# A change to a kernel

A Trainium2 kernel in raw Bass. Each change is traced through the code before it is run; then its result is given, and at the end why.

## The inputs

From the reference program:

~~~python
D_MODEL = 1024
BATCH = 1
SEQ = 512
DEPTH = 1
GRID_W = 64
HEAD_DIM = 64
N_HEADS_DIL = 8
N_HEADS_NA = 8
WIDTH_DIL = N_HEADS_DIL * HEAD_DIM
WIDTH_NA = N_HEADS_NA * HEAD_DIM
DIL_PATTERNS = ((128, 1), (512, 4), (2048, 16))
QUERY_BLOCK = 64
NA_ROWS_MAX = 8
NA_COLS = 16
T5_BUCKETS = 32
T5_MAX_DISTANCE = 1024
D_FF = 2816
CONV_WIDTH = 3
RMS_EPS = 1e-6
IN_SPLITS = (WIDTH_DIL, WIDTH_DIL, WIDTH_DIL, WIDTH_NA, WIDTH_NA, WIDTH_NA, D_MODEL, D_MODEL)
IN_COLS = sum(IN_SPLITS)
DEPTH_2 = 2
CTX_LEN = 256
N_BRANCH = 3
BRANCH_W = 1024
Q_BLOCK = 128
EPS = 1e-6
ROPE_BASE = 10000.0
NEG_INF = -1e30
MLA_HEADS = 8
MLA_NOPE = 64
MLA_ROPE = 32
MLA_V = 128
MLA_Q_RANK = 384
MLA_KV_RANK = 256
DIFF_HEADS = 8
DIFF_HD = 64
DIFF_V = 2 * DIFF_HD
SWA_HEADS = 16
SWA_KV_HEADS = 4
SWA_GROUP = SWA_HEADS // SWA_KV_HEADS
SWA_HD = 64
WINDOW = 128
D_IN = sum(IN_SPLITS_2)
_drawn_inputs = setup_inputs
def setup_inputs(seed=0):
    out = dict(first_inputs(seed))
    for name, value in second_inputs(seed + 1).items():
        if name != "x":
            out[name + "_2"] = value
    return out
def setup_inputs(seed=0):
    import zlib
    import numpy as np
    out = dict(_drawn_inputs(seed))
    spreads = {}
    factors = {'g_mix': 8.0,
     'g_ffn': 3.898,
     'conv_b': 8.0,
     'g_final': 2.714,
     'b_mod_2': 5.188,
     'norm_g_2': 5.635,
     'mla_q_norm_2': 8.0,
     'mla_kv_norm_2': 8.0,
     'diff_lq1_2': 2.911,
     'diff_lk1_2': 8.0,
     'diff_lk2_2': 6.283,
     'diff_subln_2': 8.0,
     'swa_sink_2': 8.0,
     'final_norm_2': 2.865}
    for name, (base, spread) in spreads.items():
        noise = np.random.default_rng([zlib.crc32(name.encode()), seed]).standard_normal(out[name].shape)
        drawn = base * np.exp(spread * noise) if base else spread * noise
        out[name] = __import__('jax').numpy.asarray(drawn.astype(out[name].dtype))
    for name, factor in factors.items():
        out[name] = (out[name] * factor).astype(out[name].dtype)
    return out
~~~

## The kernel

This version passes the check below. Parts that the changes do not touch are left out, as marked.

~~~python
import math
from itertools import islice
from contextlib import ExitStack
import numpy as np
import concourse.bass as bass
from concourse import mybir
F32 = mybir.dt.float32
F32R = mybir.dt.float32r
ACT = mybir.ActivationFunctionType
ALU = mybir.AluOpType
AXX = mybir.AxisListType.X
D = 1024
NK = D // 128
# ... lines 14 to 71 left out
class Stage:
    def __init__(self, kind, **kw):
        self.kind = kind
        self.p = kw
        self.base = {}
    def __getitem__(self, key):
        return self.p.get(key)
    def at(self, base):
        self.base = dict(base)
        return self
def plan():
    st = [Stage("setup"), Stage("mod"), Stage("norm", what="h1", nk=8, size=D, ctx=False)]
    units = dict(n=4, nh=3, subs=1, cq=False, first=True, unroll=1)
    st += [Stage("units", name="dil", nn=5, items=8, chunks=8, **units), Stage("units", name="na", nn=4, items=8, chunks=8, **units)]
    st += [Stage("merge", name="mix", subs=2, ctx=False), Stage("out", name="first", ctx=False)]
    st += [Stage("norm", what="h2", nk=8, size=D, ctx=False), Stage("up"), Stage("down")]
    st += [Stage("norm", what="gfinal", nk=8, size=D, ctx=False)]
    for l in range(2):
# ... lines 90 to 92 left out
        if cq:
            st += [Stage("ctxload")]
        st += [Stage("norm", what="layer", nk=8, size=D, ctx=True, l=l)]
        st += [Stage("pre", **com)]
        st += [Stage("norm", what="qn", nk=3, size=384, ctx=cq, l=l), Stage("norm", what="kvn", nk=2, size=256, ctx=True, l=l)]
        st += [Stage("units", name="mla", n=8, nh=1, nn=1, subs=1, items=ni, chunks=nc, unroll=2, **com)]
        st += [Stage("merge", name="merge", r=0, subs=1, ctx=cq, l=l)]
        st += [Stage("units", name="diff", n=8, nh=4, nn=0, subs=1, items=2 * ni, chunks=nc, unroll=1, **com)]
        st += [Stage("merge", name="merge", r=1, subs=1, ctx=cq, l=l)]
        st += [Stage("swapre", **com)]
        st += [Stage("units", name="swa", n=8, nh=2, nn=0, subs=2, items=ni, chunks=nc, unroll=1, **com)]
        st += [Stage("merge", name="merge", r=2, subs=1, ctx=cq, l=l)]
        if cq:
            st += [Stage("ctxload")]
        st += [Stage("out", name="layer", ctx=cq, l=l)]
    st += [Stage("norm", what="final", nk=8, size=D, ctx=False), Stage("store")]
# ... lines 109 to 112 left out
    keys = ("h n square square_mm rstd scaled high x_t mm_ev rope_in rope_mm roped q_mm k_mm kv_ev vt_in vt_mm v_ev z_ev tanh scores maxed exped normed "
            "pt_act pt_dve transposed o_done o_sq o_ss o_rs y bias merged up_ev gelu out_ev ctx_in").split()
# ... lines 115 to 117 left out
    for i, s in enumerate(st):
        s.base = dict(now)
# ... lines 120 to 125 left out
        elif k == "units":
            n, subs = s["n"], s["subs"]
            add(s, h=n * s["nh"], n=n * s["nn"], scores=n * subs * s["items"], maxed=n * subs * s["items"],
# ... lines 129 to 135 left out
            if s["name"] == "diff":
# ... lines 137 to 139 left out
        elif k == "merge":
            if s["subs"] == 2 or s["r"] == 2:
                s.p["h_end"] = now["h"] + 8 * s["subs"]
            add(s, h=8 * s["subs"], n=8 * s["subs"], tanh=8 * s["subs"], merged=8 * s["subs"])
        elif k == "out":
            add(s, n=8, out_ev=8)
        elif k == "up":
            s.p["h_end"] = now["h"] + 44
# ... lines 148 to 156 left out
    totals = dict(now)
    return st, totals
# ... lines 159 to 170 left out
def program(nc, w, out, scratch_t5, scratch_na):
    stages, totals = plan()
    ctx = ExitStack()
    with ctx:
        def sb(name, shape, dt=F32):
            return ctx.enter_context(nc.sbuf_tensor(name, shape, dt))
# ... lines 177 to 184 left out
        WRAW = sb("w_raw", [128, 2, NK, 128])
        WR = sb("w_high", [128, 2, NK, 128], F32R)
        WL = sb("w_low", [128, 2, NK, 128], F32R)
# ... lines 188 to 193 left out
        PP = sb("probs", [128, 5120])
# ... lines 195 to 236 left out
        def sem(name):
            return ctx.enter_context(nc.semaphore(name))
        S = {k: sem("s_" + k) for k in totals if k not in ("h", "n")}
        s_raw = [sem("s_raw0"), sem("s_raw1")]
        s_plain = [sem("s_plain0"), sem("s_plain1")]
        s_high = sem("s_whigh")
        s_low = sem("s_wlow")
        s_h = sem("s_split_done")
# ... lines 245 to 268 left out
        def cnt(s, key, t, per, off):
            return t * per + (s.base[key] + off)
        def slot(s, ring, off):
            return (s.base[ring] + off) % 2
        def half(s, ring, t, per, off):
            assert per % 2 == 0 or isinstance(t, int)
            if isinstance(t, int):
                return (t * per + s.base[ring] + off) // 2
            return t * (per // 2) + (s.base[ring] + off) // 2
        def load_split(sp, s, t, per, off, parts):
            if not isinstance(t, int) or s.base["h"] + t * per + off >= 2:
                sp.wait_ge(s_low, cnt(s, "h", t, per, off - 1))
            k = slot(s, "h", off) if not isinstance(t, int) else (s.base["h"] + t * per + off) % 2
            for dst, src in parts:
                sp.dma_start(WRAW[:, k, dst[0], dst[1]], src).then_inc(s_raw[k], 16)
        def cols(wv, c0, n=128, at=0):
            return [((slice(4 * a, 4 * a + 4), slice(at, at + n)), wv[:, 4 * a:4 * a + 4, bass.ds(c0, n)]) for a in (1, 0)]
        def load_plain(sp, s, t, per, off, parts):
            if not isinstance(t, int) or s.base["n"] + t * per + off >= 2:
                sp.wait_ge(s_n, cnt(s, "n", t, per, off - 1))
            k = slot(s, "n", off) if not isinstance(t, int) else (s.base["n"] + t * per + off) % 2
# ... lines 290 to 339 left out
        def sp_stage(sp, s):
# ... lines 341 to 345 left out
            elif k == "units":
                n, nh = s["n"], s["nh"]
# ... lines 348 to 370 left out
                elif name == "diff":
# ... lines 372 to 382 left out
            elif k == "merge":
                if s["subs"] == 2:
                    def body(t, u, i):
                        for j in range(2):
                            if not (isinstance(i, int) and i + j == 0):
# ... lines 388 to 397 left out
            elif k == "out":
                wv = wo1 if l is None else wo2[l]
# ... lines 400 to 418 left out
                    load_split(sp, s, 0, 0, g, [((slice(0, 8), slice(64 * a, 64 * a + 64)), src) for a in range(2)])
                for j in range(2):
                    load_split(sp, s, 0, 0, 4 + j, cols(win2[l], C_SV + 128 * j))
        def raw_slot(s, t, per, off):
            return (s.base["h"] + t * per + off) % 2 if isinstance(t, int) else slot(s, "h", off)
        def act_high(act, s, t, per, off):
            k = raw_slot(s, t, per, off)
            g = s.base["h"] + off + (t * per if isinstance(t, int) else 2)
            if s["h_end"] is not None and isinstance(t, int) and g >= s["h_end"]:
                return
            act.wait_ge(s_raw[k], half(s, "h", t, per, off) * 32 + 32)
# ... lines 430 to 442 stand in the diff
            k = raw_slot(s, t, per, off)
            pe.wait_ge(s_low, cnt(s, "h", t, per, off + 1))
            last = None
            for lo, n, ps in groups:
                for kc in range(NK):
                    trio = [(WR[:, k, kc, 0:m], HR[:, kc, lo:lo + n]), (WR[:, k, kc, 0:m], HL[:, kc, lo:lo + n]),
                            (WL[:, k, kc, 0:m], HR[:, kc, lo:lo + n])]
                    for j, (a, b) in enumerate(trio):
                        last = mm(ps, a, b, start=kc == 0 and j == 0, stop=kc == NK - 1 and j == 2)
                    if kc < NK - 1 or lo != groups[-1][0]:
                        yield
            last.then_inc(s_h, 1)
            yield
        def pe_split(*a, **kw):
            for _ in split_steps(*a, **kw):
                pass
        def few(steps, n):
            for _ in range(n):
# ... lines 461 to 470 left out
        def mod_block(*a):
            for _ in mod_steps(*a):
                pass
        def plain_slot(s, t, per, off):
            return (s.base["n"] + t * per + off) % 2 if isinstance(t, int) else slot(s, "n", off)
# ... lines 476 to 486 left out
        def items_of(s, i, sub):
# ... lines 488 to 498 left out
            maps = 2 if name == "diff" else 1
            for qt in range(4):
                for m in range(maps):
                    if name == "mla":
                        r, kk = slice(0, 96), KB[0:96, 0, :]
                    elif name == "diff":
                        r = slice(64 * m, 64 * m + 64)
                        kk = KB[r, 0, :]
                    else:
                        r = slice(64 * sub, 64 * sub + 64)
# ... lines 509 to 524 left out
            if cq:
                for qt in range(2):
                    for m in range(maps):
                        if name == "mla":
                            r, kk = slice(0, 96), KB[0:96, 0, :]
                        elif name == "diff":
                            r = slice(64 * m, 64 * m + 64)
                            kk = KB[r, 0, :]
                        else:
                            r = slice(64 * sub, 64 * sub + 64)
# ... lines 535 to 540 left out
        def chunks_of(s, i, sub):
# ... lines 542 to 549 left out
            if name == "swa":
                r = slice(64 * sub, 64 * sub + 64)
# ... lines 552 to 575 left out
        def done_by(n, n_side, idx):
            return max(n_side - TAIL, 0) * idx // (n - 1)
        def pe_scores(pe, s, t, u, i, sub, side, n_side):
            ui, per = s["unroll"], s["unroll"] * s["subs"]
            pe.wait_ge(S["y"], cnt(s, "y", t, per, u * s["subs"] + sub))
            n = s["items"]
            for idx, it in enumerate(items_of(s, i, sub)):
                o = (u * s["subs"] + sub) * n + idx
                if idx >= 2:
                    pe.wait_ge(S["exped"], cnt(s, "exped", t, per * n, o - 1))
                b = 2048 + 1024 * (idx % 2)
# ... lines 587 to 595 left out
                if idx:
                    few(side, done_by(n, n_side, idx) - done_by(n, n_side, idx - 1))
            for _ in side:
                pass
        def act_exps(act, s, t, u, i, sub, splits):
            n, per = s["items"], s["unroll"] * s["subs"] * s["items"]
            for idx, it in enumerate(items_of(s, i, sub)):
                o = (u * s["subs"] + sub) * n + idx
                for at, args in splits:
                    if at == idx:
                        act_high(act, *args)
                act.wait_ge(S["maxed"], cnt(s, "maxed", t, per, o + 1))
                b = 2048 + 1024 * (idx % 2)
                src = it["dst"] if s["first"] else PS[:, b + it["lo"]:b + it["hi"]]
                if s["name"] == "swa":
# ... lines 611 to 617 stand in the diff
            def maxima(idx):
                it, o = its[idx], (u * s["subs"] + sub) * n + idx
                dve.wait_ge(S["scores"], cnt(s, "scores", t, per, o + 1))
                b = 2048 + 1024 * (idx % 2)
                src = PS[:, b + it["lo"]:b + it["hi"]]
                if s["first"]:
                    v.tensor_tensor_reduce(out=it["dst"], in0=src, in1=it["bias"], scale=1.0, scalar=-3.0e38, op0=ALU.add, op1=ALU.max,
                                           accum_out=MX[:, idx:idx + 1])
                    v.drain()
                    v.tensor_scalar(NM[:, idx:idx + 1], MX[:, idx:idx + 1], -1.0, None, ALU.mult).then_inc(S["maxed"], 1)
                elif s["name"] == "swa":
                    h = 2 * i + sub
                    v.tensor_reduce(MX[:, idx:idx + 1], src, AXX, ALU.max, negate=True)
                    v.drain()
                    v.tensor_tensor(NM[:, idx:idx + 1], MX[:, idx:idx + 1], NSK[:, s["l"], h:h + 1], ALU.min).then_inc(S["maxed"], 1)
                else:
                    v.tensor_reduce(NM[:, idx:idx + 1], src, AXX, ALU.max, negate=True).then_inc(S["maxed"], 1)
            def normalise(idx):
                it, o = its[idx], (u * s["subs"] + sub) * n + idx
                dve.wait_ge(S["exped"], cnt(s, "exped", t, per, o + 1))
                one = slice(idx, idx + 1)
                if s["name"] == "swa":
                    v.tensor_tensor(SL[:, one], SL[:, one], SE[:, one], ALU.add)
                    v.drain()
                v.reciprocal(RL[:, one], SL[:, one])
                v.drain()
                if it["map"] == 0:
                    v.tensor_scalar(it["dst"], it["dst"], RL[:, one], None, ALU.mult).then_inc(S["normed"], 1)
                else:
                    v.tensor_scalar(RL[:, one], RL[:, one], NLAM[:, s["l"]:s["l"] + 1], None, ALU.mult)
                    v.drain()
# ... lines 649 to 657 stand in the diff
            normalise(n - 1)
        def pe_values(pe, s, t, u, i, sub, beside=lambda: None, side=iter(()), first=0, n_side=1):
            n, per = s["chunks"], s["unroll"] * s["subs"]
            chs = chunks_of(s, i, sub)
            po = u * s["subs"] + sub
            def turn(c):
                for j, tile in enumerate(chs[c][0]):
                    b = 2048 + 1024 * (c % 2) + 128 * j
                    last = nc.tensor.transpose(PS[:, b:b + 128], tile, ident[:, :])
                last.then_inc(S["transposed"], 1)
            def product(c):
# ... lines 669 to 686 left out
        def evac_pt(eng, s, t, u, i, sub, which, after=None):
            n, per = s["chunks"], s["unroll"] * s["subs"]
            po = u * s["subs"] + sub
            chs = chunks_of(s, i, sub)
            for c in range(which, n, 2):
# ... lines 692 to 697 left out
                if after is not None:
# ... lines 699 to 704 left out
        SCALE = {"dil": 0.125, "na": 0.125, "mla": 96.0 ** -0.5, "diff": 0.125, "swa": 0.125}
        def qk_steps(pe, s, t, u, i, ahead):
# ... lines 707 to 728 left out
            else:
                yield from split_steps(pe, s, t, s["nh"], 0, 128, tgroups(0, cq))
                if ahead and name == "diff":
# ... lines 732 to 734 left out
                yield from split_steps(pe, s, t, s["nh"], 1, 128, tgroups(2, not s["first"]))
        def side_plan(s):
            q = {"mla": 3}.get(s["name"], 8) * (2 if s["cq"] else 1)
            k = {"mla": 4, "swa": 0}.get(s["name"], 8 if s["first"] else 16)
            at = min([idx for idx in range(s["items"]) if done_by(s["items"], q + k, idx) >= q] + [s["items"]])
            return q + k, at + 1
        def pe_rope(pe, s, t, u, name):
# ... lines 742 to 744 left out
            nr = 2 if name == "diff" else 1
# ... lines 746 to 751 left out
        def v_steps(pe, s, t, u, i):
# ... lines 753 to 759 left out
            pe.wait_ge(S["roped"], cnt(s, "roped", t, ui * (2 if name == "diff" else 1), (u + 1) * (2 if name == "diff" else 1)))
# ... lines 761 to 780 left out
        def pe_proj_z(pe, s, t, u, i):
# ... lines 782 to 787 left out
            elif name == "diff":
                pe_split(pe, s, t, 4, 3, 128, tgroups(2, s["cq"]))
        def act_proj_qk(act, s, t, u, i, first=False):
# ... lines 791 to 800 left out
            per = s["nh"]
# ... lines 802 to 810 left out
                act_high(act, s, t, per, 2)
            act.wait_ge(s_h, cnt(s, "h", t, per, 2))
            for d, p in evac_cols(s, 2, KB[:, 0, :], not s["first"]):
                last = act.activation(d, p, ACT.Copy)
            last.then_inc(S["rope_in"], 1)
        def dve_rope(dve, s, key_off, t, per, x, rows, b, cos, sin):
            dve.wait_ge(S["rope_mm"], cnt(s, "rope_mm", t, per, key_off + 1))
            v = nc.vector
            tmp = EB[0:rows, 0, 0:LAT]
            v.tensor_tensor(x, x, cos, ALU.mult)
            v.tensor_tensor(tmp, PS[0:rows, 512 * b:512 * b + 512], sin, ALU.mult)
# ... lines 822 to 837 stand in the diff
                dve_rope(dve, s, 2 * u, t, 2 * ui, Q[:, 0:LAT], 128, 0, TAB["cos_hd"][:, :], TAB["sin_hd"][:, :])
                dve_rope(dve, s, 2 * u + 1, t, 2 * ui, KB[:, 0, 0:LAT], 128, 2, TAB["cos_hd"][:, :], TAB["sin_hd"][:, :])
        def act_proj_v(act, s, t, u, i, first=False):
            if s["name"] in ("mla", "swa"):
                return
            if first:
                act_high(act, s, t, s["nh"], 3)
            act.wait_ge(s_h, cnt(s, "h", t, s["nh"], 3))
            for d, p in evac_cols(s, 0, v_features(s), not s["first"]):
                last = act.activation(d, p, ACT.Copy)
# ... lines 848 to 862 stand in the diff
        def z_off(s, u):
            return {"mla": (2, u), "diff": (4, 3), "swa": (2, 1)}[s["name"]]
        def act_proj_z(act, s, t, u, i):
            if s["first"]:
                return
            per, off = z_off(s, u)
            if s["name"] != "swa":
                act_high(act, s, t, per, off + 1)
            act.wait_ge(s_h, cnt(s, "h", t, per, off + 1))
            po = {"mla": u, "diff": u, "swa": 2 * u}[s["name"]]
            act.wait_ge(S["y"], cnt(s, "y", t, s["unroll"] * s["subs"], po))
            for d, p in evac_cols(s, 2, Z, s["cq"]):
                last = act.activation(d, p, ACT.Tanh, scale=0.5)
            last.then_inc(S["tanh"], 1)
        def dve_proj_z(dve, s, t, u, i):
# ... lines 878 to 885 stand in the diff
            last.then_inc(S["z_ev"], 1)
            nc.vector.drain()
        def dve_output(dve, s, t, u, i, sub):
            name, cq, per = s["name"], s["cq"], s["unroll"] * s["subs"]
            po = u * s["subs"] + sub
            v = nc.vector
            if name != "diff":
                dve.wait_ge(S["o_done"], cnt(s, "o_done", t, per, po + 1))
            if s["first"]:
                yk = i + (0 if name == "dil" else 4)
                v.tensor_copy(Y[:, yk, 0:LAT], bank(5)).then_inc(S["y"], 1)
                return
            r = slice(64 * sub, 64 * sub + 64) if name == "swa" else slice(0, 128)
            groups = [(0, LAT, 5)] + ([(LAT, CTX, 7)] if cq else [])
            if name == "diff":
# ... lines 901 to 908 left out
            for lo, n, b in groups:
                src = EB[:, 0, lo:lo + n] if name == "diff" else PS[r, 512 * b:512 * b + n]
                dst = Y[r, bass.ds(i, 1), lo:lo + n].rearrange("p a t -> p (a t)") if not isinstance(i, int) else Y[r, i, lo:lo + n]
# ... lines 912 to 940 left out
        def moved(s):
            m = Stage(s.kind, **s.p)
            m.base = dict(s.base)
            for key, per in (("h", s["nh"]), ("n", s["nn"]), ("v_ev", 1), ("vt_in", 1), ("vt_mm", 1), ("z_ev", 1), ("rope_in", 1), ("tanh", 1), ("kv_ev", 1),
                             ("roped", 2 if s["name"] == "diff" else 1), ("rope_mm", 2 if s["name"] == "diff" else 1), ("y", s["subs"])):
                m.base[key] += per
            return m
        def splits(s, nxt, t, u, sub):
            name = s["name"]
            if name == "mla":
                return []
            if name == "swa":
                return [(0, (s, t, 2, 2) if sub == 0 else (nxt, t, 2, 1))]
            return [(0, (nxt, t, s["nh"], 1)), (side_plan(s)[1], (nxt, t, s["nh"], 2))]
        def pe_units(pe, s):
            name = s["name"]
            nxt = moved(s)
            def prologue():
                for _ in qk_steps(pe, s, 0, 0, 0, False):
                    pass
                pe_rope(pe, s, 0, 0, name)
                for _ in v_steps(pe, s, 0, 0, 0):
# ... lines 963 to 979 left out
            def wait_q(t, u):
                if s["first"]:
                    pe.wait_ge(S["rope_in"], cnt(s, "rope_in", t, s["unroll"], u + 1))
                else:
                    m = 2 if name == "diff" else 1
                    pe.wait_ge(S["roped"], cnt(s, "roped", t, s["unroll"] * m, (u + 1) * m))
            def step(t, u, i):
                wait_q(t, u)
                if name == "swa":
                    pe_scores(pe, s, t, u, i, 0, swa_z(t, u, i), nz)
                    pe_values(pe, s, t, u, i, 0)
                    pe_scores(pe, s, t, u, i, 1, qk_steps(pe, nxt, t, u, i + 1, True), n_side)
                    pe_values(pe, s, t, u, i, 1, lambda: pe_rope(pe, nxt, t, u, name))
                    return
                pe_scores(pe, s, t, u, i, 0, qk_steps(pe, nxt, t, u, i + 1, True), n_side)
                for _ in late_mods(i, (0,)):
                    pass
                values = v_steps(pe, nxt, t, u, i + 1)
# ... lines 998 to 1000 left out
                else:
                    pe_values(pe, s, t, u, i, 0, lambda: pe_rope(pe, nxt, t, u, name), values, 3)
                for rest in (mods, values, late_mods(i, (3,))):
                    for _ in rest:
                        pass
                if name == "diff":
                    pe_oss(pe, s, t, u, i)
                pe_proj_z(pe, nxt, t, u, i + 1)
                pe_turn_v(pe, nxt, t, u)
                for _ in late_mods(i, (4,)):
                    pass
            def epilogue(t, u, i):
# ... lines 1013 to 1019 left out
                for _ in mods:
# ... lines 1021 to 1024 left out
                if name == "diff":
# ... lines 1026 to 1044 left out
        def act_units(act, s):
            name = s["name"]
            nxt = moved(s)
# ... lines 1048 to 1055 left out
            def step(t, u, i):
                act_exps(act, s, t, u, i, 0, splits(s, nxt, t, u, 0))
                if s["first"]:
                    load_bias(act, s, i + 1)
                if name == "swa":
                    evac_pt(act, s, t, u, i, 0, 0, lambda c: act_proj_z(act, s, t, u, i) if c == 0 else None)
                    act_exps(act, s, t, u, i, 1, splits(s, nxt, t, u, 1))
                    act_proj_qk(act, nxt, t, u, i + 1)
                    evac_pt(act, s, t, u, i, 1, 0)
                    return
                act_proj_qk(act, nxt, t, u, i + 1)
                evac_pt(act, s, t, u, i, 0, 0, lambda c: act_high(act, nxt, t, 4, 3) if name == "diff" and c == 2 else None)
                if name == "diff":
                    act_osq(act, s, t, u, i)
                act_proj_v(act, nxt, t, u, i + 1)
                act_proj_z(act, nxt, t, u, i + 1)
            def epilogue(t, u, i):
                act_exps(act, s, t, u, i, 0, splits(s, nxt, t, u, 0) if name == "swa" else [])
# ... lines 1074 to 1079 left out
                if name == "diff":
# ... lines 1081 to 1086 left out
            else:
                units(act, s, prologue, step, epilogue)
        def dve_bias(dve, s, i):
            if s["first"]:
                per = 16 if s["name"] == "dil" else 64
                dve.wait_ge(S["bias"], s.base["bias"] + per * (i + 1))
            if s["name"] == "na":
                for j in range(2):
                    bt = BT[:, j, :].rearrange("p (a c) -> p a c", c=64)
                    nc.vector.tensor_tensor(bt, bt, TAB["colmask"][:, :].unsqueeze(1).to_broadcast([128, 14, 64]), ALU.add)
                nc.vector.drain()
        def dve_units(dve, s):
# ... lines 1099 to 1120 stand in the diff
                evac_pt(dve, s, t, u, i, 0, 1, beside)
                dve_output(dve, s, t, u, i, 0)
                dve_proj_v(dve, nxt, t, u, i + 1)
# ... lines 1124 to 1136 stand in the diff
                prologue()
                for i in range(7):
                    step(i, 0, i)
                epilogue(7, 0, 7)
            else:
                units(dve, s, prologue, step, epilogue)
            if name == "na":
                dve.wait_ge(s_n, s.base["n"] + 16)
                modulation(nc.vector, 16, 48, bank(1, 64), V_BADA + 16)
                modulation(nc.vector, 48, 52, bank(1, 8, 64), V_BMOD)
                nc.vector.drain()
                norm_scale(nc.vector, 1, 32, 0, V_GFFN)
# ... lines 1149 to 1174 left out
        def act_norm(act, s):
            nk = s["nk"]
            if s["what"] in ("h1", "h2", "layer"):
                act_high(act, Stage("first", h_end=None).at(s.base), 0, 0, 0)
# ... lines 1179 to 1187 left out
            last.then_inc(S["rstd"], 1)
            if s["what"] in ("h1", "h2", "layer"):
                for kc in range(nk):
                    act.wait_ge(S["scaled"], s.base["scaled"] + kc + 1)
                    for x, lo, n, a, b in norm_source(s, kc):
                        last = act.activation(HR[:, kc, lo:lo + n], TU[:, kc % 2, lo:lo + n], ACT.Identity, bias=b)
                    last.then_inc(S["high"], 1)
        def dve_norm(dve, s):
            v = nc.vector
            dve.wait_ge(S["rstd"], s.base["rstd"] + 1)
            n0 = TOK if s["ctx"] else LAT
# ... lines 1199 to 1206 stand in the diff
                    v.scalar_tensor_tensor(out=HL[:, kc, lo:lo + n], in0=TU[:, kc % 2, lo:lo + n], scalar=b,
                                           in1=HR[:, kc, lo:lo + n].bitcast(F32), op0=ALU.add, op1=ALU.subtract)
                v.drain()
            for kc in range(s["nk"]):
                for x, lo, n, a, b in norm_source(s, kc):
                    dst = TU[:, kc % 2, lo:lo + n] if split else x
                    last = v.scalar_tensor_tensor(out=dst, in0=x, scalar=a, in1=RS[:, lo:lo + n], op0=ALU.mult, op1=ALU.mult)
                if split:
                    last.then_inc(S["scaled"], 1)
                    if kc:
                        low(kc - 1)
            if split:
                low(s["nk"] - 1)
        def pe_stage(pe, s):
# ... lines 1221 to 1249 left out
            elif k == "merge":
                subs = s["subs"]
                def body(t, u, i):
                    for j in range(subs):
                        off = u * subs + j
                        gb = j if subs == 2 else 0
                        if subs == 2:
                            if s.base["tanh"] + j > 0 or not isinstance(t, int):
# ... lines 1258 to 1262 left out
                        if s.base["merged"] + off > 0:
                            pe.wait_ge(S["merged"], cnt(s, "merged", t, 2, off))
# ... lines 1265 to 1275 left out
            elif k == "out":
                def body(t, u, i):
                    kk = pe_wait_plain(pe, s, t, 2, u)
                    if s.base["out_ev"] > 0 or not isinstance(t, int):
# ... lines 1280 to 1292 left out
            elif k == "up":
                def body(t, u, i):
                    for j in range(2):
                        if not (isinstance(i, int) and i < 2):
# ... lines 1297 to 1350 left out
        def act_stage(act, s):
# ... lines 1352 to 1357 left out
                act.activation(CS[:, 1, :, 1], VT[:, V_CC:V_CC + 8], ACT.Tanh, scale=0.5).then_inc(s_cs, 1)
                act.wait_ge(s_setup, 5)
                act.activation(LT[:, :], LT[:, :], ACT.Exp).then_inc(s_ref, 1)
            elif k == "norm":
                act_norm(act, s)
            elif k == "units":
                act_units(act, s)
            elif k == "merge":
                subs = s["subs"]
                def body(t, u, i):
                    for j in range(subs):
# ... lines 1369 to 1375 stand in the diff
                        last.then_inc(S["tanh"], 1)
                if subs == 2:
                    body(0, 0, 0)
                    with act.Fori(1, 7) as t:
                        body(t, 0, t)
                    body(7, 0, 7)
                elif s["r"] == 2:
                    with act.Fori(0, 3) as t:
                        for u in range(2):
                            body(t, u, t * 2 + u)
                    for u in range(2):
# ... lines 1387 to 1415 left out
        def dve_stage(dve, s):
            k, l = s.kind, s["l"]
            v = nc.vector
            if k == "setup":
# ... lines 1420 to 1449 left out
                for ll in range(2):
                    li = 0.8 - 0.6 * math.exp(-0.3 * ll)
                    v.tensor_tensor(NLAM[:, ll:ll + 1], LT[:, 2 * ll + 1:2 * ll + 2], LT[:, 2 * ll:2 * ll + 1], ALU.subtract)
# ... lines 1453 to 1458 left out
            elif k == "mod":
                dve.wait_ge(s_mod, 4)
                modulation(v, 0, 16, PS[:, 0:32], V_BADA)
                v.drain()
                norm_scale(v, 0, 8, 0, V_GMIX)
            elif k == "norm":
                dve_norm(dve, s)
            elif k == "units":
                dve_units(dve, s)
            elif k == "merge":
                subs = s["subs"]
# ... lines 1470 to 1476 stand in the diff
                        groups = evac_cols(s, 2 + j if subs == 2 else 2, SQ[:, off % 2, :], s["ctx"])
                        for d, p in groups:
                            v.scalar_tensor_tensor(out=d, in0=d, scalar=1.0, in1=p, op0=ALU.add, op1=ALU.mult)
                        v.drain()
                        nn = TOK if s["ctx"] else LAT
                        dst = M[:, i, 0:nn] if isinstance(i, int) else M[:, bass.ds(i, 1), 0:nn].rearrange("p a t -> p (a t)")
                        if fresh:
                            v.tensor_scalar(dst, SQ[:, off % 2, 0:nn], 0.5, None, ALU.mult).then_inc(S["merged"], 1)
                        else:
                            v.scalar_tensor_tensor(out=dst, in0=SQ[:, off % 2, 0:nn], scalar=0.5, in1=dst, op0=ALU.mult, op1=ALU.add)\
                             .then_inc(S["merged"], 1)
# ... lines 1488 to 1501 left out
            elif k == "out":
                g0 = 16 if l is None else 64 + 24 * l
# ... lines 1504 to 1507 left out
                        big = XT if lo == 0 else CT
                        dst = big[:, bass.ds(i, 1), :].rearrange("p a t -> p (a t)")
                        gate = MOD[:, bass.ds(i + g0, 1), c]
                        last = v.scalar_tensor_tensor(out=dst, in0=ps, scalar=gate, in1=dst, op0=ALU.mult, op1=ALU.add)
                    last.then_inc(S["out_ev"], 1)
                repeat(dve, 8, 2, body)
            elif k == "up":
                def gated(t, u, i):
                    dve.wait_ge(S["gelu"], cnt(s, "gelu", t, 2, u + 1))
                    b = 1024 * (u % 2)
                    v.tensor_tensor(F[:, bass.ds(i, 1), :].rearrange("p a t -> p (a t)"), PP[:, b:b + 512], PP[:, b + 512:b + 1024], ALU.mult)
# ... lines 1519 to 1525 stand in the diff
                        c = i + NF * j
                        cw = [VT[:, bass.ds(c + b, 1)] for b in (V_CW0, V_CW1, V_CW2, V_CB)]
                        v.tensor_scalar(U, ps, cw[1], cw[3], ALU.mult, ALU.add)
                        v.drain()
                        v.scalar_tensor_tensor(out=U[:, 1:512], in0=ps[:, 0:511], scalar=cw[0], in1=U[:, 1:512], op0=ALU.mult, op1=ALU.add)
                        v.drain()
                        v.scalar_tensor_tensor(out=U[:, 0:511], in0=ps[:, 1:512], scalar=cw[2], in1=U[:, 0:511], op0=ALU.mult, op1=ALU.add)\
# ... lines 1533 to 1539 stand in the diff
                    for u in range(2):
                        body(t, u, t * 2 + u)
                for u in range(2):
                    body(NF // 2 - 1, u, NF - 2 + u)
                gated(NF // 2 - 1, 1, NF - 1)
                dve.wait_ge(s_n, s.base["n"] + 44)
                modulation(v, 52, 96, bank(7, 88), V_BMOD + 4)
                v.drain()
                for a, (m0, c, g) in enumerate(((56, 0, V_NG), (56, 1, V_NG), (80, 0, V_NG + 8), (80, 1, V_NG + 8))):
                    norm_scale(v, a + 2, m0, c, g)
            elif k == "down":
                for hf in range(2):
                    dve.wait_ge(s_n, s.base["n"] + 11 * (hf + 1))
                    for m in range(4):
                        kc = 4 * hf + m
                        v.scalar_tensor_tensor(out=XT[:, kc, :], in0=bank(kc), scalar=MOD[:, 40 + kc, 0:1], in1=XT[:, kc, :],
# ... lines 1556 to 1562 stand in the diff
                    for d, p in evac_cols(s, 2 * (j % 2), dst, s["cq"] or j >= 3, rows):
                        last = v.tensor_copy(d, p)
                    last.then_inc(S["mm_ev"], 1)
                v.drain()
                dve_rope(dve, s, 0, 0, 1, Q[0:96, 0:LAT], 96, 0, TAB["cos_mla"][:, :], TAB["sin_mla"][:, :])
# ... lines 1568 to 1574 stand in the diff
                        v.tensor_copy(KB[:, j, :], PS[:, 512 * b:512 * b + TOK]).then_inc(S["mm_ev"], 1)
                    else:
                        v.tensor_copy(PP[:, TOK * (j - 4):TOK * (j - 3)], PS[:, 512 * b:512 * b + TOK]).then_inc(S["mm_ev"], 1)
                v.drain()
                for g in range(4):
                    dve_rope(dve, s, g, 0, 1, KB[:, g, 0:LAT], 128, 4 + g, TAB["cos_hd"][:, :], TAB["sin_hd"][:, :])
                for e in range(2):
                    dve.wait_ge(S["vt_mm"], s.base["vt_mm"] + e + 1)
                    v.tensor_copy(VB[:, :, 128 * e:128 * e + 128], PS[:, 1024 * e:1024 * e + TOK].rearrange("p (a d) -> p a d", d=128))
            elif k == "ctxload":
                for j in range(4):
                    dve.wait_ge(S["x_t"], s.base["x_t"] + 8 + j + 1)
# ... lines 1587 to 1595 left out
        block = ctx.enter_context(nc.Block())
        @block.sync
        def _(sp):
            for s in stages:
                sp_stage(sp, s)
            o = out[0].rearrange("(a p) d -> p a d", p=128)
            for a in range(4):
                sp.wait_ge(s_out, 2 * a + 2)
                sp.dma_start(o[:, a, :], YM[:, 1024 * a:1024 * a + 1024]).then_inc(s_load, 16)
            sp.wait_ge(s_load, sum_loads + 64)
            sp.wait_ge(s_scr, 160)
        @block.tensor
        def _(pe):
            for s in stages:
                pe_stage(pe, s)
                fence(pe, s)
        @block.scalar
        def _(act):
# ... lines 1614 to 1619 stand in the diff
                dve_stage(dve, s)
                fence(dve, s)
INPUTS = ("x c w_ada b_ada g_mix w_in rel_bias na_rpb w_branch_dil w_branch_na w_out g_ffn w_up conv_w conv_b w_down g_final "
          "c_2 ctx_2 c_ctx_2 w_mod_2 b_mod_2 norm_g_2 w_in_2 mla_q_norm_2 mla_w_uq_2 mla_kv_norm_2 mla_w_ukv_2 diff_lq1_2 diff_lk1_2 "
          "diff_lq2_2 diff_lk2_2 diff_subln_2 swa_sink_2 w_branch_2 w_out_2 final_norm_2").split()
def kernel(**inputs):
    import numpy as _np
    import concourse.bacc as _bacc
    from concourse import mybir as _mybir
    from concourse.bass_utils import run_bass_kernel_spmd as _run
    nc = _bacc.Bacc("TRN2", target_bir_lowering=False, num_devices=1)
# ... lines 1631 to 1643 left out
~~~

## The check

Each version is built for the chip and then run in the instruction-level simulator with its race detector on. The run must end, and the outputs must be finite and agree with the reference within bounds. A version can fail by a data race, a semaphore race, a deadlock, NaN or inf, wrong values, a read of memory that it has not written, or a refusal by the build. The simulator fills memory that was never written with NaN and refuses most reads of bytes that still belong to an earlier tile.

## Change 1, to the kernel above

~~~diff
--- before.py
+++ after.py
@@ -430,13 +430,11 @@
             if g >= 2:
                 act.wait_ge(s_h, cnt(s, "h", t, per, off - 1))
             act.activation(WR[:, k], WRAW[:, k], ACT.Copy).then_inc(s_high, 1)
-        def dve_low(dve, s, t, per, off):
-            k = raw_slot(s, t, per, off)
-            g = s.base["h"] + off + (t * per if isinstance(t, int) else 2)
-            if s["h_end"] is not None and isinstance(t, int) and g >= s["h_end"]:
-                return
-            dve.wait_ge(s_high, cnt(s, "h", t, per, off + 1))
-            nc.vector.tensor_tensor(WL[:, k], WRAW[:, k], WR[:, k].bitcast(F32), ALU.subtract).then_inc(s_low, 1)
+        def pool_lows(pool):
+            for g in range(totals["h"]):
+                k = g % 2
+                pool.wait_ge(s_high, g + 1)
+                nc.gpsimd.tensor_tensor(WL[:, k], WRAW[:, k], WR[:, k].bitcast(F32), ALU.subtract).then_inc(s_low, 1)
         def mm(*a, **kw):
             return nc.tensor.matmul(*a, **kw)
         def split_steps(pe, s, t, per, off, m, groups):
@@ -611,7 +609,7 @@
                     h = 2 * i + sub
                     act.activation(SE[:, idx:idx + 1], NM[:, idx:idx + 1], ACT.Exp, bias=SK[:, s["l"], h:h + 1])
                 act.activation(it["dst"], src, ACT.Exp, bias=NM[:, idx:idx + 1], accum_out=SL[:, idx:idx + 1]).then_inc(S["exped"], 1)
-        def dve_softmax(dve, s, t, u, i, sub, splits):
+        def dve_softmax(dve, s, t, u, i, sub):
             n, per = s["items"], s["unroll"] * s["subs"] * s["items"]
             its = items_of(s, i, sub)
             v = nc.vector
@@ -649,9 +647,6 @@
                     v.scalar_tensor_tensor(out=it["acc"], in0=it["dst"], scalar=RL[:, one], in1=it["acc"], op0=ALU.mult,
                                            op1=ALU.add).then_inc(S["normed"], 1)
             for idx in range(n):
-                for at, args in splits:
-                    if at + 1 == idx:
-                        dve_low(dve, *args)
                 maxima(idx)
                 if idx:
                     normalise(idx - 1)
@@ -822,16 +817,11 @@
             v.drain()
             v.tensor_tensor(x, x, tmp, ALU.add).then_inc(S["roped"], 1)
             v.drain()
-        def dve_proj_qk(dve, s, t, u, i, first=False):
+        def dve_proj_qk(dve, s, t, u, i):
             name, ui = s["name"], s["unroll"]
             if name == "mla":
                 dve_rope(dve, s, u, t, ui, Q[0:96, 0:LAT], 96, 0, TAB["cos_mla"][:, :], TAB["sin_mla"][:, :])
                 return
-            per = s["nh"]
-            if first:
-                dve_low(dve, s, t, per, 1)
-                if name != "swa":
-                    dve_low(dve, s, t, per, 2)
             if name == "swa":
                 dve_rope(dve, s, u, t, ui, Q[:, 0:LAT], 128, 0, TAB["cos_hd"][:, :], TAB["sin_hd"][:, :])
             if name == "diff":
@@ -848,15 +838,13 @@
             last.then_inc(S["vt_in"], 1)
             if s["first"] and not first:
                 act_high(act, s, t, s["nh"], 3)
-        def dve_proj_v(dve, s, t, u, i, first=False):
+        def dve_proj_v(dve, s, t, u, i):
             name = s["name"]
             if name == "swa":
                 return
             if name == "mla":
                 dve.wait_ge(s_n, cnt(s, "n", t, 2, u + 1))
             else:
-                if s["first"] or first:
-                    dve_low(dve, s, t, s["nh"], 3)
                 dve.wait_ge(S["vt_mm"], cnt(s, "vt_mm", t, s["unroll"], u + 1))
             nt = 4 if s["first"] else 6
             nc.vector.tensor_copy(VB[:, 0:nt, 0:128], PS[:, 0:128 * nt].rearrange("p (a d) -> p a d", d=128)).then_inc(S["v_ev"], 1)
@@ -878,8 +866,6 @@
             if s["first"]:
                 return
             per, off = z_off(s, u)
-            if s["name"] != "swa":
-                dve_low(dve, s, t, per, off + 1)
             dve.wait_ge(S["tanh"], cnt(s, "tanh", t, s["unroll"], u + 1))
             for d, p in evac_cols(s, 2, Z, s["cq"]):
                 last = nc.vector.scalar_tensor_tensor(out=d, in0=d, scalar=1.0, in1=p, op0=ALU.add, op1=ALU.mult)
@@ -1099,22 +1085,20 @@
             name = s["name"]
             nxt = moved(s)
             def prologue():
-                dve_proj_qk(dve, s, 0, 0, 0, True)
-                dve_proj_v(dve, s, 0, 0, 0, True)
+                dve_proj_qk(dve, s, 0, 0, 0)
+                dve_proj_v(dve, s, 0, 0, 0)
                 if name != "swa":
                     dve_proj_z(dve, s, 0, 0, 0)
             def step(t, u, i):
                 def beside(c):
                     if c == 1:
                         dve_proj_qk(dve, nxt, t, u, i + 1)
-                    if c == 3 and name == "diff":
-                        dve_low(dve, nxt, t, 4, 3)
                 dve_bias(dve, s, i)
-                dve_softmax(dve, s, t, u, i, 0, splits(s, nxt, t, u, 0))
+                dve_softmax(dve, s, t, u, i, 0)
                 if name == "swa":
                     evac_pt(dve, s, t, u, i, 0, 1, lambda c: dve_proj_z(dve, s, t, u, i) if c == 3 else None)
                     dve_output(dve, s, t, u, i, 0)
-                    dve_softmax(dve, s, t, u, i, 1, splits(s, nxt, t, u, 1))
+                    dve_softmax(dve, s, t, u, i, 1)
                     evac_pt(dve, s, t, u, i, 1, 1, beside)
                     dve_output(dve, s, t, u, i, 1)
                     return
@@ -1124,13 +1108,13 @@
                 dve_proj_z(dve, nxt, t, u, i + 1)
             def epilogue(t, u, i):
                 dve_bias(dve, s, i)
-                dve_softmax(dve, s, t, u, i, 0, splits(s, nxt, t, u, 0) if name == "swa" else [])
+                dve_softmax(dve, s, t, u, i, 0)
                 if name == "swa":
                     dve_proj_z(dve, s, t, u, i)
                 evac_pt(dve, s, t, u, i, 0, 1)
                 dve_output(dve, s, t, u, i, 0)
                 if name == "swa":
-                    dve_softmax(dve, s, t, u, i, 1, [])
+                    dve_softmax(dve, s, t, u, i, 1)
                     evac_pt(dve, s, t, u, i, 1, 1)
                     dve_output(dve, s, t, u, i, 1)
             if name == "swa":
@@ -1199,8 +1183,6 @@
             v.reciprocal(RS[:, 0:n0], RS[:, 0:n0])
             v.drain()
             split = s["what"] in ("h1", "h2", "layer")
-            if split:
-                dve_low(dve, Stage("first", h_end=None).at(s.base), 0, 0, 0)
             def low(kc):
                 dve.wait_ge(S["high"], s.base["high"] + kc + 1)
                 for x, lo, n, a, b in norm_source(s, kc):
@@ -1369,7 +1351,7 @@
                         off = u * subs + j
                         act_high(act, s, t, 2, off + 1)
                         act.wait_ge(s_h, cnt(s, "h", t, 2, off + 1))
-                        if s.base["merged"] + off >= 2 or not isinstance(t, int):
+                        if not isinstance(t, int) or s.base["merged"] + t * 2 + off >= 2:
                             act.wait_ge(S["merged"], cnt(s, "merged", t, 2, off - 1))
                         for d, p in evac_cols(s, j if subs == 2 else 0, SQ[:, off % 2, :], s["ctx"]):
                             last = act.activation(d, p, ACT.Tanh, scale=0.5)
@@ -1470,7 +1452,6 @@
                 def body(t, u, i):
                     for j in range(subs):
                         off = u * subs + j
-                        dve_low(dve, s, t, 2, off + 1)
                         dve.wait_ge(S["tanh"], cnt(s, "tanh", t, 2, off + 1))
                         dve.wait_ge(s_n, cnt(s, "n", t, 2, off + 1))
                         fresh = j == 0 if subs == 2 else s["r"] == 0
@@ -1519,7 +1500,6 @@
                     v.drain()
                 def body(t, u, i):
                     for j in range(2):
-                        dve_low(dve, s, t, 4, 2 * u + j + 2)
                         dve.wait_ge(s_h, cnt(s, "h", t, 4, 2 * u + j + 1))
                         b = 1024 * u + 512 * j
                         U, ps = PP[:, b:b + 512], bank(2 * u + j)
@@ -1533,7 +1513,6 @@
                          .then_inc(S["up_ev"], 1)
                         if j == 0 and not (isinstance(i, int) and i == 0):
                             gated(t, u - 1, i - 1)
-                dve_low(dve, s, 0, 4, 1)
                 for u in range(2):
                     body(0, u, u)
                 with dve.Fori(1, NF // 2 - 1) as t:
@@ -1556,7 +1535,6 @@
                                                op0=ALU.mult, op1=ALU.add)
             elif k == "pre":
                 for j in range(6):
-                    dve_low(dve, s, 0, 0, j + 1)
                     dve.wait_ge(s_h, s.base["h"] + j + 1)
                     rows = slice(0, 96) if j == 5 else slice(0, 128)
                     dst = Q if j == 5 else M[:, j, :]
@@ -1568,7 +1546,6 @@
                 v.tensor_copy(KB[64:96, 0, :], Q[64:96, :])
             elif k == "swapre":
                 for j in range(6):
-                    dve_low(dve, s, 0, 0, j + 1)
                     dve.wait_ge(s_h, s.base["h"] + j + 1)
                     b = 2 * (j % 2)
                     if j < 4:
@@ -1614,6 +1591,9 @@
             for s in stages:
                 act_stage(act, s)
                 fence(act, s)
+        @block.gpsimd
+        def _(pool):
+            pool_lows(pool)
         @block.vector
         def _(dve):
             for s in stages:
~~~

### Trace

1. The hunks, in order.
- `dve_low` is replaced by `pool_lows`: `totals["h"]` trips on GpSimd, slot `g % 2`; reads `WRAW`, `WR`, writes `WL`; waits `s_high`, increments `s_low`.
- `dve_softmax`, `dve_proj_qk`, `dve_proj_v`: parameters `splits`/`first` and the `dve_low` calls go.
- `dve_proj_z`, `dve_units`: calls and arguments go.
- `dve_norm`: the low for offset 0 goes.
- ACT merge: the condition on the `S["merged"]` wait gains `t * 2`; touches `SQ[:, off % 2]`.
- DVE merge, up, pre, swapre: `dve_low` calls go.
- A `@block.gpsimd` stream is added, with no `fence`.

2. Legality. `WRAW`, `WR`, `WL` are `sb(...)` tensors, so no PSUM operand reaches GpSimd. Each operand is `[128, 8, 128]` from partition 0; inputs are F32, the output is F32R. The Trainium skill does not say whether a GpSimd `tensor_tensor` may write float32r, so this stays an open build risk. The subtraction raw minus rounded raw is elementwise fp32, the same value on either engine.

3. Counts. Does `s_high` reach `totals["h"]`, and no more? `pe.wait_ge(s_low, cnt(s, "h", t, per, off + 1))` treats `s_low` as a global count of h, so the old code gave one low per index in order, and each low waited `s_high` at index + 1. Prefetches past the end of a stage that has `h_end` are cut by `g >= s["h_end"]`; `up` has h_end = base + 44, a merge with subs = 2 or r = 2 has base + 8·subs. The last h stage is the layer-1 merge with r = 2, whose h_end is set: epilogue `body(3, 1, 7)` asks `off + 1 = 2`, g = base + 2 + 6 = base + 8, skipped. The highs therefore stop at g = total − 1, and the last pool wait, `s_high >= total`, is met.

4. The ring, by hand.
- g = 0: DMA to slot 0, two parts, `s_raw[0]` = 32; ACT waits 0·32 + 32, writes `WR[:, 0]`, `s_high` = 1; pool waits 1, writes `WL[:, 0]`, `s_low` = 1; PE waits 1, `s_h` = 1.
- g = 1: the same on slot 1.
- g = 2: SP waits `s_low >= cnt(.., off - 1)` = 1, so the pool read of `WRAW[:, 0]` is complete, and so is ACT's read, through `s_high` = 1. ACT waits `s_h >= 1`: PE has finished with `WR[:, 0]` and `WL[:, 0]`, and PE itself waited `s_low >= 1`, so the pool read of `WR[:, 0]` is over. Pool waits `s_high >= 3` and then overwrites `WL[:, 0]`, behind the same chain.
- Any g: `act.wait_ge(s_h, cnt(s, "h", t, per, off - 1))` closes both write-after-read hazards. In hardware loops g is taken as base + off + 2, so the wait is kept.

5. GpSimd neighbours. The Trainium skill's "GPSIMD Engine Reference" warns that consecutive instructions are no barrier between cores. Trips g and g + 1 touch opposite slots. Can `s_low` = g + 1 arrive by another trip? Trip g + 2 needs `s_high >= g + 3`, hence `s_h >= g + 1`, hence PE's wait already passed. Trip g + 1 may overlap trip g, but each core serves the same 16 partitions of both in order, and completion needs all eight cores, so the increments keep their order.

6. Deadlock. The lows formerly sat at fixed points of the DVE stream; now each depends only on `s_high`. Every removed wait was on DVE, so no cycle can be added there. The changed ACT wait is examined in step 8.

7. Orderings lost. Each `dve_low(g)` carried three implied edges: DVE after ACT up to high g; PE split g after all earlier DVE work; SP load g + 2 after the same DVE work. The second matters, because splits write PSUM that DVE reads.
- Merge: split banks are read by ACT `evac_cols(s, j ... 0)`. Old order: low(off + 1) came after DVE's merged work for off − 1. PE has `pe.wait_ge(S["merged"], cnt(s, "merged", t, 2, off))` at line 1264, and a `tanh` wait for subs = 2; lines 1258 to 1262 are left out.
- Up: DVE reads `bank(2 * u + j)`; old low(g + 2) followed the evacuation of g − 1, but split g + 4 reuses the bank of g, and PE has a guarded wait `if not (isinstance(i, int) and i < 2)`, whose body is left out.
- Pre: DVE trip j read banks `2 * (j % 2)`. Old order on DVE: low(j + 1), wait `s_h >= j + 1`, copy j. Split j + 2 rewrites the banks of j and waited on low(j + 2), which came after copy j. That edge is now gone. Copy j increments `S["mm_ev"]`, whose evident consumer is PE; the PE lines for pre and swapre are left out.

8. ACT merge wait. First merge, base merged = 0, subs = 2, per = 2. `body(0, 0, 0)`: off 0 and 1 give 0 and 1, no wait, as before. `Fori(1, 7)`: `not isinstance(t, int)` short-circuits. `body(7, 0, 7)`: old test 0 + off >= 2 was false, so the wait was skipped; new test 14 + off >= 2 waits merged >= 13, then 14. DVE's merged count 14 (trip index 13) needs tanh 14, emitted by ACT earlier, so no cycle. The old cover was: `s_h >= 15` → split 14 → low 14, emitted after DVE's merged for index 12, the last user of `SQ[:, 0]`. The new wait for 13 replaces exactly that edge, and 14 covers `SQ[:, 1]`. Later merges have base >= 16 and always wait.

9. Units, Z projection. `dve_proj_z` reads banks `evac_cols(s, 2, Z, cq)`, increments `S["z_ev"]`. The next PE writes to banks 2–3 are the k split of the following unit, `tgroups(2, ...)`, inside `pe_scores`. They are emitted as side steps only at idx >= 1 and after the q steps; for diff, q = 8 of 24 steps, so idx >= 2 has passed `exped`, which follows `maxed` from DVE instructions later than `dve_proj_z`. `z_ev` is also carried in `moved`; its PE wait lies in omitted lines. For swa, `dve_proj_z` precedes the sub-1 softmax, and the next `swa_z` follows `wait_q` on `roped`, incremented later on DVE.

10. Units, v and q. DVE copies `PS[:, 0:128 * nt]` to `VB` with `v_ev`; the next q split writes `tgroups(0, cq)`. Old low(nxt, 1) fed the k split, while the q split (off 0) used the low from `dve_proj_z`, after `dve_proj_v`'s copy in non-first stages. In first stages low(3) preceded the copy, so that edge never covered it and the passing code needs another wait at lines 707–734; `if ahead and name == "diff"` shows such a wait site. The q split also starts after scores of idx 1; those lines decide and are not printed.

11. Rope. `dve_rope` reads banks 0 and 2 in `beside`; the v split follows `pe.wait_ge(S["roped"], ...)` in `v_steps`. The z split to banks 2 comes later on PE, behind that wait.

12. Norm. The old low ran before `HL` was written, so it never ordered `HL` for PE; `fence` or an omitted wait does. DVE keeps its `rstd` and `high` waits.

13. Weighing. The ring is closed by printed waits, counts agree, and the one printed place that leaned on the removed edge receives its own wait. The riskiest new access is the pool write of `WL[:, k]`, closed by `pool.wait_ge(s_high, g + 1)` with ACT's `s_h` wait. Open risks: a PSUM race in pre, swapre or the q split, decided in unprinted lines, and the F32R output. The forecast is a pass.

Verdict before the run: it passes the check (chance of passing: 62 in 100).

### Result

The version passed the check. It also gave the right result on a Trainium2 chip.

## Why change 1 passed

A near version failed with a data race:

~~~text
RaceCondition: Single-core race (core 0)
WRITE(probs) without proper synchronization with prior op READ(probs) which is DVE instruction #463, but this WRITE is only synchronized with DVE instructions through #461.
Prior Instruction I-15576 : DVE TensorScalarPtr out=[dt.float32@y_and_merged_set:R[DVE_tmp_15564][[12288, 128], [1, 512]]] in=[dt.float32@probs_set+768:[[5120, 128], [1, 512]], 0.5, dt.float32@y_and_merged_set:R[DVE_tmp_15564][[12288, 128], [1, 512]]] op0=AluOpType.mult reverse0=False op1=AluOpType.add reverse1=False apply_transpose=False is_tensor_scalar_addr=False is_scalar_tensor_tensor=True is_tensor_tensor_scan=False negate_second_output=False  update:S[s_merged]++1
[cut]
~~~

From that version to this one:

~~~diff
--- before.py
+++ after.py
@@ -1352,5 +1352,5 @@
                         act_high(act, s, t, 2, off + 1)
                         act.wait_ge(s_h, cnt(s, "h", t, 2, off + 1))
-                        if s.base["merged"] + off >= 2 or not isinstance(t, int):
+                        if not isinstance(t, int) or s.base["merged"] + t * 2 + off >= 2:
                             act.wait_ge(S["merged"], cnt(s, "merged", t, 2, off - 1))
                         for d, p in evac_cols(s, j if subs == 2 else 0, SQ[:, off % 2, :], s["ctx"]):
~~~

The change moves each weight's low half from `dve_low` to GpSimd. The slots stay ordered by printed waits: `pool.wait_ge(s_high, g + 1)`, and in `act_high` the `s_h` wait before `WR[:, k]` is rewritten.

The weak place is an order that `dve_low` gave indirectly. A low for split g stood in the DVE stream after the `S["merged"]` work of g − 2; PE waits `s_low`, and ACT waits `s_h`. That chain protected `SQ[:, off % 2]` in the first merge's `body(7, 0, 7)`, where `s.base["merged"] + off >= 2` reads 0 or 1 and skips the wait. With `t * 2` the test reads 14 and 15, and ACT waits for merged ≥ 13 and ≥ 14 before its Tanh overwrites the slot.

The near version lacks that term. Its message names the prior read: a DVE `scalar_tensor_tensor` with scalar 0.5 on `probs`, 512 wide, updating `s_merged`, which matches `in0=SQ[:, off % 2, 0:nn], scalar=0.5` (so `SQ` likely lies in `PP`). The write is cut off; it is likely the Tanh of `off` = 1 in that last body, over the read made by DVE's trip t = 6.

The rule: a write must be ordered after the other engine's earlier read of the same bytes, directly or through a chain of semaphores. The message states it, and the Trainium skill's "Trainium Architecture — The Big Picture" says engines synchronize only through semaphores.

The trace in hindsight. The forecast was right. Step 8 decided it: it found the skipped wait in `body(7, 0, 7)`, the old cover through split and low, and the new waits for 13 and 14, all of which recount correctly. Step 9's count for diff, q = 8 of 24 steps, holds only without `cq`; with `cq`, `side_plan` gives 16 of 32. Steps 7, 9, 10 and 12 rested on left-out PE lines (pre, swapre, up, the q split, `z_ev`, `fence`), and step 3 inferred `totals["h"]` from a partly printed plan. The race detector's pass settles those PSUM doubts for the check; the build and the correct chip result settle the F32R output on GpSimd. Step 13 named the `WL[:, k]` write as riskiest, while the near version broke at `SQ`.

To carry over. When an instruction moves to another engine, list the buffers that its old place in the stream ordered through a chain of semaphores, and evaluate each conditional wait at those buffers with real numbers, peeled first and last trips included.
